# A change to a kernel

A Trainium2 kernel in raw Bass. Each change is traced through the code before it is run; then its result is given, and at the end why.

## The inputs

From the reference program:

~~~python
D_MODEL = 1024
BATCH = 1
SEQ = 512
DEPTH = 1
DEC_BATCH = 8
DEC_SEQ = 16
PAST_LEN = 1024
CHUNK = 64
CONV_W = 4
LRU_WIDTH = 1024
LRU_HEADS = 8
LRU_BLOCK = LRU_WIDTH // LRU_HEADS
LRU_C = 8.0
D_INNER = 2 * D_MODEL
SSD_HEAD_DIM = 64
SSD_HEADS = D_INNER // SSD_HEAD_DIM
SSD_GROUPS = 4
HEADS_PER_GROUP = SSD_HEADS // SSD_GROUPS
D_STATE = 128
SSD_CONV_DIM = D_INNER + 2 * SSD_GROUPS * D_STATE
N_BRANCH = 2
FFN_DIM = 2816
EPS = 1e-6
IN_COLS = 2 * LRU_WIDTH + D_INNER + SSD_CONV_DIM + SSD_HEADS + N_BRANCH * D_MODEL
kernel_name = 'hybrid_rglru_ssd_macaron_stream_step'
~~~

The reference program's inputs, by name, type and shape:

~~~text
x_prompt: float32 [1, 512, 1024]
x_sample: float32 [8, 16, 1024]
state_lru_conv: float32 [1, 8, 3, 1024]
state_lru_h: float32 [1, 8, 1024]
state_ssd_conv: float32 [1, 8, 3, 3072]
state_ssd_h: float32 [1, 8, 32, 64, 128]
norm_ffn1_g: float32 [1, 1024]
ffn1_w_up: float32 [1, 1024, 5632]
ffn1_w_down: float32 [1, 2816, 1024]
norm_mix_g: float32 [1, 1024]
w_in: float32 [1, 1024, 9248]
b_gate: float32 [1, 2048]
lru_conv_w: float32 [1, 4, 1024]
lru_conv_b: float32 [1, 1024]
lru_w_rg: float32 [1, 8, 128, 128]
lru_b_rg: float32 [1, 1024]
lru_w_ig: float32 [1, 8, 128, 128]
lru_b_ig: float32 [1, 1024]
lru_lambda: float32 [1, 1024]
ssd_conv_w: float32 [1, 4, 3072]
ssd_conv_b: float32 [1, 3072]
ssd_dt_bias: float32 [1, 32]
ssd_A_log: float32 [1, 32]
ssd_D: float32 [1, 32]
ssd_norm_g: float32 [1, 2048]
w_br_lru: float32 [1, 1024, 1024]
w_br_ssd: float32 [1, 2048, 1024]
w_out: float32 [1, 1024, 1024]
norm_ffn2_g: float32 [1, 1024]
ffn2_w_up: float32 [1, 1024, 5632]
ffn2_w_down: float32 [1, 2816, 1024]
norm_final_g: float32 [1024]
~~~

## The kernel

This version passes the check below. Parts that the changes do not touch are left out, as marked.

~~~python
from contextlib import ExitStack
import concourse.bass as bass
from concourse import mybir
F32 = mybir.dt.float32
F32R = mybir.dt.float32r
ACT = mybir.ActivationFunctionType
ALU = mybir.AluOpType
P = 128
D_MODEL = 1024
SEQ, DEC_B, DEC_L = 512, 8, 16
TOK = SEQ + DEC_B * DEC_L
HALF = TOK // 2
KT = D_MODEL // P
NT = TOK // P
FFN = 2816
FFN_GROUPS = [8, 8, 6]
HEADS, HD, NS = 32, 64, 128
GROUPS, HPG = 4, 8
PAIRS = HPG // 2
# ... lines 20 to 22 left out
HIST = 3
BLOCKS, BLOCK = TOK // DEC_L, HIST + DEC_L
LAST = SEQ // DEC_L - 1
TAIL = HIST * (1 + DEC_B)
EPS = 1e-6
# ... lines 28 to 56 left out
        before, beside, behind, sampled_unit, middle, after = FILL[g]
# ... lines 58 to 76 left out
U_AT, O_AT = {}, {}
U_OUT, O_OUT = U_GRP, O_GRP
for name, units, outs in mixer_order():
    U_AT[name], O_AT[name] = U_OUT, O_OUT
    U_OUT, O_OUT = U_OUT + units, O_OUT + outs
# ... lines 82 to 94 stand in the diff
LV = 11
LA_G2, LA_TR, LA_TI, LA_TG, LA_A, LA_T2, LA_A2, LA_SQ = range(1, 9)
LA = 8
# ... lines 98 to 105 left out
N_PARAMS, N_CONST = 19, 17
SEMAPHORES = """const xin0 xin1 xin2 xin3 xin4 params w_in0 w_in1 w_hi_done w_lo_done out_ready out_free
sq_clear sq_done sq_part sq_added sq_summed ln_ready rs_act rs_step xn_done xh_done xl_done ff_th ff_s ff_hi ff_lo start_v start_a g1_in w_part0 w_part1 w_part2 w_part_hi w_part_lo g1_mm g1_cp hist_mm vec_mm
# ... lines 109 to 115 stand in the diff
    return ap.rearrange("p (h c) -> p h c", h=2)
def sampled(ap):
    return ap.rearrange("p (b c) -> p b c", b=DEC_B)
def layer(nc, x_prompt, x_sample, state_lru_conv, state_lru_h, state_ssd_conv, state_ssd_h,
# ... lines 120 to 125 left out
    ctx = ExitStack()
    with ctx:
        def sb(stack, name, shape, dt=F32):
            return stack.enter_context(nc.sbuf_tensor(name, shape, dt))
        s = {n: ctx.enter_context(nc.semaphore(n)) for n in SEMAPHORES}
# ... lines 131 to 135 left out
        resid = sb(ctx, "resid", [P, KT, TOK])
# ... lines 137 to 141 left out
        ident = sb(ctx, "ident", [P, P])
        ones = sb(ctx, "ones", [P, P])
        le_mask = sb(ctx, "le_mask", [P, 2, P])
        gt_mask = sb(ctx, "gt_mask", [P, 2, P])
        gt_r = sb(ctx, "gt_r", [P, 2, P], F32R)
# ... lines 147 to 153 stand in the diff
        h0_lru = sb(ctx, "h0_lru", [P, KT, DEC_B])
        h_tail = sb(ctx, "h_tail", [P, KT, 1 + DEC_B])
        head_row = sb(ctx, "head_row", [P, 3, HEADS])
        eps_col = sb(ctx, "eps_col", [P, 1])
        ln_col = sb(ctx, "ln_col", [P, 1])
        squares = sb(ctx, "squares", [P, 2, TOK])
        rstd = sb(ctx, "rstd", [P, TOK])
        rtmp = sb(ctx, "rtmp", [P, TOK])
        rvar = sb(ctx, "rvar", [P, TOK])
# ... lines 163 to 166 left out
        with ExitStack() as sc:
# ... lines 168 to 175 left out
            ff_g = sb(sc, "ff_g", [P, TOK])
            ff_h = sb(sc, "ff_h", [P, TOK])
            with ExitStack() as first:
                hist_rows = sb(first, "hist_rows", [DEC_B * HIST, CONV_TILES * P])
# ... lines 180 to 189 stand in the diff
        acc_ssd = sb(mix, "acc_ssd", [P, KT, TOK])
        ext = sb(mix, "ext", [P, BLOCKS, BLOCK])
        gbuf = sb(mix, "gbuf", [P, TOK])
        dt_col = sb(mix, "dt_col", [P, NT, HEADS])
# ... lines 194 to 231 left out
        pu = [ctx.enter_context(nc.psum_tensor(f"pu{i}", [P, 2, 512], F32)) for i in range(2)]
        pn = [ctx.enter_context(nc.psum_tensor(f"pn{i}", [P, 2, 512], F32)) for i in range(2)]
        x_spill = nc.dram_tensor("x_spill", [P, KT * TOK], F32, kind="Internal").ap()
        e_spill = nc.dram_tensor("e_spill", [HEADS, TOK], F32, kind="Internal").ap()
# ... lines 236 to 238 left out
        def xft(g, k):
            return xf[:, k, :] if k < PAIRS else bc[:, g % 2, k - PAIRS, :]
        def xbc_tile(g, k):
# ... lines 242 to 247 stand in the diff
                (U_FFN2, O_FFN2, 22, ffn2_w_up[0], ffn2_w_down[0]))
        W_IN = w_in[0]
        h_src = state_ssd_h[0].rearrange("b (q two) p n -> q (two p) b n", two=2)
        h_dst = ssd_h_s[0].rearrange("b (q two) p n -> q (two p) b n", two=2)
# ... lines 252 to 258 left out
        def _(sp):
            def load(k, base, per, i, src, nk=KT, wide=False):
                side = (base + k) % 2
                if not (isinstance(i, int) and base + per * i + k < 2):
                    sp.wait_ge(s["w_lo_done"], per * i + (base + k - 1))
                dst = w_raw[:, side, 0:nk, :]
                if wide:
                    dst = w_raw[:, side, :, :].rearrange("p (k two) c -> p k (two c)", two=2)
                sp.dma_start(dst, src).then_inc(s[f"w_in{side}"], 16)
# ... lines 268 to 324 left out
            for r in range(4):
                load_branch(GROUPS - 1, r)
            with sp.Fori(0, KT // 2) as i:
                for k in range(2):
# ... lines 329 to 339 stand in the diff
            steps = [0]
            def chain(ins):
# ... lines 342 to 362 left out
            chain(pool.tensor_tensor(half_mask[:, :], seq_mask[:, 0:DEC_B // 2], seq_mask[:, DEC_B // 2:], ALU.add))
            assert steps[0] == N_CONST, steps
            rows = [(ssd_conv_w[0].rearrange("w (k p) -> (w k) p", p=P), 0, 0),
                    (ssd_conv_b[0].rearrange("(k p) -> k p", p=P), 0, V_SCB),
# ... lines 367 to 387 stand in the diff
            pool.memset(h_tail[:, 0, 0:1], 0.0).then_inc(s["htail_in"], 1)
            pool.wait_ge(s["htail_in"], 1)
# ... lines 390 to 393 left out
            def last_rows(n, c):
                pool.wait_ge(s["ext_in"], n * 4 + 4)
                dst = tail[:, bass.ds(c, 1), :].rearrange("p o (b w) -> p (o b) w", w=HIST)
                pool.tensor_copy(dst, ext[:, LAST:BLOCKS, DEC_L:BLOCK]).then_inc(s["tail_in"], 1)
# ... lines 398 to 404 left out
            def lru_tails(j):
                pool.wait_ge(s["lru_v"], j * LV + LV_SCAN)
                dst = h_tail[:, bass.ds(j, 1), :].rearrange("p o b -> p (o b)")
# ... lines 408 to 422 left out
            for g in range(GROUPS):
                def load_decay(t):
                    rows = e_spill[g * HPG:(g + 1) * HPG, t * P:(t + 1) * P].rearrange("(q two) c -> two q c", two=2)
# ... lines 426 to 479 left out
            pool.wait_ge(s["yn_lo_done"], GROUPS * PAIRS)
# ... lines 481 to 485 left out
            pool.dma_start(x_res[:, :, :].rearrange("p k t -> p (k t)"), x_spill).then_inc(s["reload"], 16)
            for m in range(2, KT):
                pool.wait_ge(s["ml_done"], m - 1)
                load_merge(m)
            pool.wait_ge(s["hs_out0"], GROUPS * 32)
            pool.wait_ge(s["hs_out1"], GROUPS * 32)
            pool.wait_ge(s["tail_cp"], TAIL_OUTS)
            pool.dma_start(lru_conv_p[0, 0], tail_rows[0:HIST, 0:D_MODEL]).then_inc(s["tails_out"], 16)
            pool.dma_start(ssd_conv_p[0, 0], tail_rows[0:HIST, D_MODEL:]).then_inc(s["tails_out"], 16)
            pool.dma_start(lru_conv_s[0].rearrange("b w c -> (b w) c"), tail_rows[HIST:TAIL, 0:D_MODEL]).then_inc(s["tails_out"], 16)
# ... lines 496 to 505 stand in the diff
                if not (isinstance(o, int) and o < 2):
                    pe.wait_ge(s["out_free"], o - 1)
            def products(dst, side, tiles, hi, lo, ready=None):
# ... lines 509 to 517 left out
                ins.then_inc(s["out_ready"], 1)
# ... lines 519 to 522 left out
            def norm_sum(sq_end):
                pe.wait_ge(s["sq_added"], sq_end)
# ... lines 525 to 550 left out
            def first_unit():
                open_out(O_FFN1)
                dst = out(O_FFN1)
# ... lines 554 to 657 left out
            for g in range(GROUPS):
# ... lines 659 to 686 left out
                def inner(t):
                    sv(t, SV_G)
                    for h in range(HPG):
                        r = HD * (h % 2)
                        ins = pe.matmul(pn[0][r:r + HD, 0, (h // 2) * P:(h // 2 + 1) * P], xd[:, h, :], lmat[:, h, :],
                                        start=True, stop=True)
                    ins.then_inc(s["ssd_p"], 1)
# ... lines 694 to 700 stand in the diff
                    scores(t)
                    fill(beside[t])
                    inner(t)
# ... lines 704 to 735 left out
                def new_states(qq):
                    for a in range(2):
# ... lines 738 to 740 left out
                        for b in range(2):
                            rows = slice(b * HD, (b + 1) * HD)
# ... lines 743 to 763 left out
            pe.wait_ge(s["rs_act"], 2 * (GROUPS + 1) + 1)
            pe.wait_ge(s["rs_step"], 4 * (GROUPS + 1) + 1)
            for a in range(TAIL_OUTS):
                if a >= 2:
                    pe.wait_ge(s["tail_cp"], a - 1)
                src, rows = (tail, TAIL) if a < 4 else (h_tail, 1 + DEC_B)
                for b in range(8):
                    ins = pe.transpose(pn[a % 2][0:rows, b // 4, (b % 4) * P:(b % 4 + 1) * P],
                                       src[:, 8 * (a % 4) + b, :], ident[:, :])
                ins.then_inc(s["tail_mm"], 1)
            with pe.Fori(0, KT // 2) as i:
                for k in range(2):
# ... lines 776 to 788 stand in the diff
                side = u % 2
                act.wait_ge(s[f"w_in{side}"], i * (8 * per) + 16 * (u // 2 + 1))
                act.activation(w_hi[:, side, :, :], w_raw[:, side, :, :], ACT.Copy).then_inc(s["w_hi_done"], 1)
            def take(u, o, per_u, per_o, i):
                act.wait_ge(s["out_ready"], i * per_o + (o + 1))
                cut_weights(u + 2, per_u, i)
            def square_tile(sq, side, src, dst=None):
                if not (isinstance(sq, int) and sq < 2):
                    act.wait_ge(s["sq_added"], sq - 1)
                act.activation(dst or squares[:, side, 0:src.shape[1]], src, ACT.Square).then_inc(s["sq_done"], 1)
            def norm_rstd(n, scale, tmp=rtmp[:, :]):
                act.activation(ln_col[:, :], eps_col[:, :], ACT.Ln).then_inc(s["ln_ready"], 1)
                act.wait_ge(s["ln_ready"], n + 1)
                act.wait_ge(s["sq_summed"], n + 1)
                act.activation(halves(tmp), pn[0][:, :, 0:HALF], ACT.Ln, scale=scale,
                               bias=eps_col[:, 0:1]).then_inc(s["rs_act"], 1)
                act.wait_ge(s["rs_act"], n * 2 + 1)
                act.activation(rstd[:, :], tmp, ACT.Exp, scale=-0.5).then_inc(s["rs_act"], 1)
            def norm_cut(xn0, count, hi):
                for k in range(count):
                    act.wait_ge(s["xn_done"], xn0 + (k + 1))
                    act.activation(hi[:, k, :], squares[:, k % 2, :], ACT.Copy).then_inc(s["xh_done"], 1)
            def ffn(u, o, ci, n_norm, mid_hi, final):
                norm_rstd(n_norm, 1.0 / D_MODEL)
                for gi, n, uu, ou, cc, ud, od in ffn_plan(u, o, ci):
                    def up_pair(i):
                        take(uu, ou, 2, 2, i)
                        act.wait_ge(s["out_free"], i * 2 + (ou + 1))
                        act.activation(ff_t[:, :], ff_g[:, :], ACT.Tanh, scale=0.5).then_inc(s["ff_th"], 1)
                        take(uu + 1, ou + 1, 2, 2, i)
                        act.wait_ge(s["out_free"], i * 2 + (ou + 2))
                        act.activation(feature_tile(mid_hi, i), ff_h[:, :], ACT.Copy).then_inc(s["ff_hi"], 1)
# ... lines 821 to 824 left out
                    if gi == 0 and not final:
                        lru_decay()
                    last = final and gi == len(FFN_GROUPS) - 1
# ... lines 828 to 836 stand in the diff
                act.activation(w_hi[:, 0, 2 * c:2 * c + 2, :], w_raw[:, 0, 2 * c:2 * c + 2, :], ACT.Copy).then_inc(
                    s["w_part_hi" if c < 3 else "w_hi_done"], 1)
            act.wait_ge(s["conv"], 1)
            act.activation(ln_col[:, :], eps_col[:, :], ACT.Square)
            for t in range(NT):
# ... lines 842 to 844 left out
                act.activation(squares[:, :, 0:512], x_rows[:, t, :].rearrange("p (b c) -> p b c", b=2), ACT.Square,
                               accum_out=xss[:, t:t + 1]).then_inc(s["sq_done"], 1)
            act.wait_ge(s["g1_cp"], 1)
            act.wait_ge(s["out_free"], NT)
            for k in range(KT):
                if k % 2 == 0:
                    cut_part(k // 2)
                act.activation(act_hi[:, k, :], resid[:, k, :], ACT.Copy, scale=g1[:, k:k + 1]).then_inc(s["xh_done"], 1)
# ... lines 853 to 864 left out
            def to_ext(o, n, dst, w, bias):
                pair = pu[o % 2][:, :, 0:HALF].rearrange("p h (b c) -> p h b c", c=DEC_L)
                half = BLOCKS // 2
# ... lines 868 to 910 left out
            act.activation(dt_e[:, :, :], dt_e[:, :, :], ACT.Exp, scale=-1.0).then_inc(s["dt_a"], 1)
            act.activation(head_row[:, 2, :], head_row[:, 1, :], ACT.Exp).then_inc(s["dt_a"], 1)
# ... lines 913 to 917 left out
            act.activation(da_hr[:, :, :], da_col[:, :, :], ACT.Copy).then_inc(s["dt_a"], 1)
            act.wait_ge(s["dt_p"], 2)
            act.activation(dd_col[:, :, :].rearrange("p t h -> p (t h)"), pn[1][:, 0, 0:NT * HEADS], ACT.Exp).then_inc(s["dt_a"], 1)
            act.activation(e_tot[:, :, :].rearrange("p t h -> p (t h)"), pn[1][:, 1, 0:(NT - 1) * HEADS], ACT.Exp).then_inc(s["dt_a"], 1)
            act.activation(e_col[:, :, :].rearrange("p t h -> p (t h)"), pn[1][:, 1, NT * HEADS:2 * NT * HEADS], ACT.Exp).then_inc(s["dt_a"], 1)
# ... lines 923 to 925 left out
            act.activation(e_row[:, SEQ:TOK], pn[0][0:HEADS, 1, 0:P], ACT.Copy).then_inc(s["dt_a"], 1)
            lru_head(3)
            with act.Fori(4, KT - 1) as j:
                lru_head(j)
# ... lines 930 to 935 stand in the diff
                take_mix(("gl", m))
                before = {3: 1, 4: 2, 5: 4, 6: 5, 7: 6}
                if m in before:
                    act.wait_ge(s[f"gl_out{before[m] % 2}"], 16 * (before[m] // 2 + 1))
                act.activation(halves(gl_buf[m]), out(O_AT["gl", m]), ACT.Tanh, scale=0.5,
                               bias=v(V_BG + m)).then_inc(s["gl_th"], 1)
            def lru_branch(m):
                take_mix(("bl", m))
# ... lines 944 to 956 stand in the diff
                take_mix(("z", g, q))
                if g:
                    act.wait_ge(s["yz"], (g - 1) * SQG + SQG)
                act.activation(halves(sz[:, q, :]), out(O_AT["z", g, q]), ACT.Tanh, scale=0.5).then_inc(s["z_th"], 1)
            def xbc(g, k):
                name = ("xb", g, k)
                n, c = XB_AT[name], xbc_tile(g, k)
                take_mix(name)
# ... lines 965 to 970 stand in the diff
                act.activation(rtmp[:, :], xft(g, k), ACT.Tanh).then_inc(s["xb_th"], 1)
            def branch(g, r):
                take_mix(("br", g, r), 1)
# ... lines 974 to 992 left out
            build_m(0, 0)
            for g in range(GROUPS):
# ... lines 995 to 1002 stand in the diff
                    act.wait_ge(s["ssd_p"], g * SP_GRP + SP * t + SP_CB)
                    act.activation(b_tok[:, :], pn[0][:, 1, 0:P], ACT.Copy).then_inc(s["ssd_a"], 1)
# ... lines 1005 to 1013 left out
                    if t == NT - 2:
                        act.wait_ge(s["hp_mm"], g + 1)
                        act.activation(hp_rows[:, :, :].rearrange("p q n -> p (q n)"), pn[1][:, 1, :], ACT.Copy).then_inc(s["hp_cp"], 1)
# ... lines 1017 to 1022 left out
                for q in range(PAIRS):
                    act.wait_ge(s["yz"], g * SQG + q + 1)
                    square_tile(SQ_GRP + g * SQG + q, q % 2, xf[:, q, 0:SEQ])
                fill(middle)
                for qq in range(2):
                    for a in range(2):
                        act.wait_ge(s["out_free"], O_AT["new", g, qq] + a + 1)
# ... lines 1030 to 1032 left out
                act.wait_ge(s["yz"], g * SQG + SQG)
                square_tile(SQ_GRP + g * SQG + PAIRS, 0, xf[:, 0:PAIRS, SEQ:TOK],
                            squares[:, 0, 0:PAIRS * P].rearrange("p (q c) -> p q c", q=PAIRS))
                fill(after)
# ... lines 1037 to 1046 stand in the diff
                act.wait_ge(s["mg_v"], m + 1)
                act.activation(act_hi[:, m, :], merged[:, m % 2, 0, :], ACT.Copy).then_inc(s["mh_done"], 1)
            def tail_out(a):
                act.wait_ge(s["tail_mm"], a + 1)
                dst, rows_ = (tail_rows[:, a * D_MODEL:(a + 1) * D_MODEL], TAIL) if a < 4 else (htail_rows[:, :], 1 + DEC_B)
                act.activation(dst.rearrange("p (b c) -> p b c", b=2), pn[a % 2][0:rows_, :, :], ACT.Copy).then_inc(s["tail_cp"], 1)
# ... lines 1053 to 1061 left out
            with act.Fori(0, KT // 2) as i:
                for k in range(2):
                    take(U_OUT + k, O_OUT + k, 2, 2, i)
                    act.wait_ge(s["out_free"], i * 2 + (O_OUT + k + 1))
                    square_tile(i * 2 + (SQ_FFN2 + k), k, feature_tile(resid, i * 2 + k))
                    act.activation(feature_tile(h_hi, i * 2 + k), feature_tile(resid, i * 2 + k), ACT.Copy,
# ... lines 1068 to 1081 stand in the diff
                return dve.scalar_tensor_tensor(out=dst, in0=a, scalar=scalar, in1=b, op0=op0, op1=op1)
            def cut_weights(u, per, i):
                side = u % 2
                dve.wait_ge(s["w_hi_done"], i * per + (u + 1))
                dve.tensor_tensor(w_lo[:, side, :, :], w_raw[:, side, :, :], w_hi[:, side, :, :].bitcast(F32),
                                  ALU.subtract).then_inc(s["w_lo_done"], 1)
            def take(u, o, per_u, per_o, i, ahead=True):
                if ahead:
                    cut_weights(u + 2, per_u, i)
                dve.wait_ge(s["out_ready"], i * per_o + (o + 1))
            def clear_sum(n):
                dve.memset(rvar[:, :], 0.0).then_inc(s["sq_clear"], 1)
                dve.wait_ge(s["sq_clear"], n + 1)
            def add_square(sq, side, n=TOK):
# ... lines 1096 to 1108 stand in the diff
                step(4, stt(r, t, 1.5, r, ALU.add, ALU.mult))
            def norm(n, xh0, src, count, scale, gain, hi, lo):
                norm_scale(n, scale)
# ... lines 1112 to 1116 left out
                for k in range(count):
# ... lines 1118 to 1120 left out
                    stt(squares[:, k % 2, :], src[:, k, :], v(gain(k)), r, ALU.mult, ALU.mult).then_inc(s["xn_done"], 1)
                for k in range(count - 2, count):
                    rest(k)
            def ffn(u, o, ci, n_norm, mid_hi, mid_lo, final):
                norm_scale(n_norm, 1.0 / D_MODEL)
                dve.wait_ge(s["rs_step"], n_norm * 4 + 4)
                for gi, n, uu, ou, cc, ud, od in ffn_plan(u, o, ci):
                    def up_pair(i):
                        take(uu, ou, 2, 2, i)
                        dve.tensor_tensor(halves(ff_g[:, :]), halves(rstd[:, :]), out(ou), ALU.mult).then_inc(s["out_free"], 1)
                        dve.wait_ge(s["ff_th"], i + (cc + 1))
                        stt(ff_a[:, :], ff_t[:, :], 1.0, ff_g[:, :], ALU.add, ALU.mult).then_inc(s["ff_s"], 1)
# ... lines 1133 to 1136 left out
                        dve.tensor_tensor(halves(ff_h[:, :]), halves(ff_a[:, :]), out(ou + 1), ALU.mult).then_inc(s["out_free"], 1)
# ... lines 1138 to 1146 left out
                        lru_decay()
                    last = final and gi == len(FFN_GROUPS) - 1
                    def down(i, k, ahead=True):
# ... lines 1150 to 1159 stand in the diff
                    if last:
                        for k in range(2):
                            down(KT // 2 - 1, k, False)
            def chained(name, base, ins, j):
                ins.then_inc(s[name], 1)
                dve.wait_ge(s[name], base + j)
            def lru_decay():
# ... lines 1167 to 1177 left out
                chained("start_v", 0, dve.tensor_scalar(lru_c[:, :], lt[7], -4.0, None, ALU.mult), 9)
                for n, (a, b) in enumerate(((V_SCW, V_SCB + 24), (V_BR, V_BI + KT), (V_SNG, V_BG + 2 * KT))):
                    chained("start_v", 0, dve.tensor_scalar(vec[:, a:b], vec[:, a:b], 0.5, None, ALU.mult), 10 + n)
            def first_rows():
# ... lines 1182 to 1190 stand in the diff
            dve.wait_ge(s["const"], 2)
            for t in range(NT):
                dve.wait_ge(s["out_ready"], t + 1)
                dve.tensor_copy(resid[:, :, t * P:(t + 1) * P].rearrange("p (b k) t -> p b k t", b=2),
                                pu[t % 2][:, :, :].rearrange("p b (k t) -> p b k t", k=4)).then_inc(s["out_free"], 1)
                dve.wait_ge(s["sq_done"], SQ_X + t + 1)
                dve.tensor_scalar(rvar[:, t * P:(t + 1) * P], ident[:, :], xss[:, t:t + 1], None,
                                  ALU.mult).then_inc(s["sq_added"], 1)
            dve.wait_ge(s["out_free"], NT)
# ... lines 1200 to 1275 left out
            dve.tensor_copy(halves(dt_raw[:, :]), out(O_DT)[0:HEADS]).then_inc(s["out_free"], 1)
# ... lines 1277 to 1297 left out
            with dve.Fori(4, KT - 1) as j:
                lru_head(j)
# ... lines 1300 to 1305 stand in the diff
                dve.tensor_scalar(gl_buf[m], gl_buf[m], 1.0, None, ALU.add).then_inc(s["out_free"], 1)
            def lru_branch(m):
                take_mix(("bl", m))
# ... lines 1309 to 1317 stand in the diff
                stt(halves(sz[:, q, :]), halves(sz[:, q, :]), 1.0, out(O_AT["z", g, q]), ALU.add, ALU.mult).then_inc(s["out_free"], 1)
            def branch_out(g, r, m):
                o = O_AT["br", g, r] + m
                if m == 1:
                    cut_weights(U_AT["br", g, r] + 2, 0, 0)
                dve.wait_ge(s["out_ready"], o + 1)
                acc = acc_ssd[:, 2 * r + m, :]
                n = (g - 1) * KT + 2 * r + m
                if g == 0:
                    dve.wait_ge(s["rs_step"], 4 * 2 + 4)
                    dve.tensor_tensor(halves(acc), halves(rstd[:, :]), out(o), ALU.mult).then_inc(s["out_free"], 1)
                elif g < GROUPS - 1:
# ... lines 1330 to 1333 left out
                    dve.tensor_tensor(halves(br_t), halves(rstd[:, :]), out(o), ALU.mult).then_inc(s["out_free"], 1)
                    dve.wait_ge(s["out_free"], o + 1)
                    dve.tensor_tensor(acc, acc, br_t, ALU.add).then_inc(s["br_s"], 1)
                else:
                    dve.wait_ge(s["br_s"], n - KT + 1)
                    dve.tensor_tensor(halves(acc), halves(acc), out(o), ALU.add).then_inc(s["out_free"], 1)
# ... lines 1340 to 1342 left out
            def xbc_taps(g, k):
# ... lines 1344 to 1346 left out
                convolve(xft(g, k), KT + n, 0, 0, O_AT[name], c + V_SCW, 24)
            def xbc_silu(g, k):
                dve.wait_ge(s["xb_th"], XB_AT["xb", g, k] + 1)
# ... lines 1350 to 1356 stand in the diff
            lru_gate(0)
            lru_split(KT - 1)
            xbc(0, 4)
            xbc(0, 5)
            for g in range(GROUPS):
# ... lines 1362 to 1372 left out
                def per_head(ap):
                    return ap.unsqueeze(2).to_broadcast([P, HPG, HD])
# ... lines 1375 to 1382 stand in the diff
                    done(dve.tensor_tensor(cbm[:, :], pn[0][:, 1, P:2 * P], le_mask[:, t // (NT - 1), :], ALU.mult))
                    x_tok = pn[0][:, 0, :].rearrange("p (h d) -> p h d", h=HPG)
# ... lines 1385 to 1448 left out
                        dve.tensor_tensor(hv, hv, pu[o % 2][:, :, :], ALU.add).then_inc(s["out_free"], 1)
# ... lines 1450 to 1476 left out
                dve.wait_ge(s["sq_done"], SQ_GRP + g * SQG + SQG)
                sampled_sum = rvar[:, SEQ:TOK]
                for q in range(PAIRS):
                    ins = dve.tensor_tensor(sampled_sum, sampled_sum, squares[:, 0, q * P:(q + 1) * P], ALU.add)
# ... lines 1481 to 1483 left out
                    else:
                        ins.then_inc(s["sq_added"], 1)
                fill(after)
                if g == GROUPS - 1:
                    break
                for q in range(PAIRS):
# ... lines 1490 to 1499 stand in the diff
                                  ALU.subtract).then_inc(s["yn_lo_done"], 1)
            for q in range(PAIRS):
                if q >= 2:
                    split_last(q - 2)
# ... lines 1504 to 1509 stand in the diff
                dve.wait_ge(s["mh_done"], k + 1)
                dve.tensor_tensor(act_lo[:, k, :], merged[:, k % 2, 0, :], act_hi[:, k, :].bitcast(F32),
                                  ALU.subtract).then_inc(s["ml_done"], 1)
            for r in range(4):
                for m in range(2):
# ... lines 1515 to 1520 left out
                    dve.wait_ge(s["out_free"], O_AT["br", GROUPS - 1, r] + m + 1)
                    dve.tensor_tensor(gate, gate, acc_ssd[:, k, :], ALU.mult).then_inc(s["mg_b"], 1)
                    dve.wait_ge(s["mg_b"], k + 1)
                    dve.tensor_tensor(part, part, gate, ALU.add).then_inc(s["mg_v"], 1)
            merged_lo(KT - 1)
            dve.wait_ge(s["reload"], 16)
            dve.wait_ge(s["ml_done"], KT)
            clear_sum(1 + GROUPS)
            with dve.Fori(0, KT // 2) as i:
                for k in range(2):
                    take(U_OUT + k, O_OUT + k, 2, 2, i)
                    stt(halves(feature_tile(resid, i * 2 + k)), out(O_OUT + k), 0.5,
                        halves(feature_tile(x_res, i * 2 + k)), ALU.mult, ALU.add).then_inc(s["out_free"], 1)
                    add_square(i * 2 + (SQ_FFN2 + k), k)
# ... lines 1535 to 1556 stand in the diff
        'ssd_conv_w', 'ssd_conv_b', 'ssd_dt_bias', 'ssd_A_log', 'ssd_D', 'ssd_norm_g',
        'w_br_lru', 'w_br_ssd', 'w_out', 'norm_ffn2_g', 'ffn2_w_up', 'ffn2_w_down', 'norm_final_g']
_OUTS = [(1, SEQ, D_MODEL), (DEC_B, DEC_L, D_MODEL),
# ... lines 1560 to 1577 left out
~~~

## The check

Each version is built for the chip and then run in the instruction-level simulator with its race detector on. The run must end, and the outputs must be finite and agree with the reference within bounds. A version can fail by a data race, a semaphore race, a deadlock, NaN or inf, wrong values, a read of memory that it has not written, or a refusal by the build. The simulator fills memory that was never written with NaN and refuses most reads of bytes that still belong to an earlier tile.

## Change 1, to the kernel above

~~~diff
--- before.py
+++ after.py
@@ -82,13 +82,14 @@
 U_FFN2, O_FFN2 = U_OUT + KT, O_OUT + KT
 U_END, O_FIN = U_FFN2 + FFN_UNITS, O_FFN2 + FFN_UNITS
 TAIL_OUTS = 5
-NORM_AT = PAIRS - 1
+NORM_AT = 2
 XB_AT = {name: n for n, name in enumerate(name for name in U_AT if name[0] == "xb")}
 V_SCW, V_SCB, V_LCB = 0, 96, 120
 V_LCW, V_BR, V_BI, V_LAM, V_NF1, V_NMIX, V_NF2, V_SNG, V_BG = (128 + x for x in (0, 32, 40, 48, 56, 64, 72, 80, 96))
-V_SET1 = 112
+V_NFIN = 128 + 112
+V_SET1, V_END = 120, 248
 SQG = PAIRS + 1
-SQ_X, SQ_MIX, SQ_GRP, SQ_FFN2 = 0, NT, NT + KT, NT + KT + GROUPS * SQG
+SQ_X, SQ_MIX, SQ_GRP, SQ_FFN2, SQ_FIN = 0, NT, NT + KT, NT + KT + GROUPS * SQG, NT + 2 * KT + GROUPS * SQG
 XH_FFN1, XH_MIX, XH_FFN2 = 0, KT, 2 * KT
 XN_MIX = 0
 LV_P, LV_Q, LV_LA, LV_IX, LV_V, LV_U0, LV_AH, LV_U1, LV_A0, LV_SCAN, LV_Y = range(1, 12)
@@ -109,7 +110,7 @@
 hist_in ext_in conv tail_in wg_in gates_mm lru_v lru_a htail_in spill e_out es_in0 es_in1 yl_hi_done yl_lo_done
 dt_v dt_a dt_p gtr xb_th xb_out z_th m_built ht_zero ssd_p ssd_a ssd_v bseq
 h0_in0 h0_in1 hs_step hs_out0 hs_out1 hp_mm hp_cp hp_out yz yn_hi_done yn_lo_done br_s gl_th gl_out0 gl_out1 gs_th gs_out
-ma_in0 ma_in1 mg_b mg_v mh_done ml_done reload tail_mm tail_cp tails_out gfin fin_a fin_v y_dma""".split()
+ma_in0 ma_in1 mg_b mg_v mh_done ml_done reload tail_mm tail_cp tails_out gfin fin_a fin_v y_a y_v y_dma""".split()
 def feature_tile(buf, i):
     return buf[:, bass.ds(i, 1), :].rearrange("p o n -> p (o n)")
 def halves(ap):
@@ -147,7 +148,8 @@
         seq_mask = sb(ctx, "seq_mask", [P, DEC_B])
         half_mask = sb(ctx, "half_mask", [P, DEC_B // 2])
         d_skip = sb(ctx, "d_skip", [P, GROUPS * PAIRS])
-        vec = sb(ctx, "vec", [P, 240])
+        d_row = sb(ctx, "d_row", [P, HEADS])
+        vec = sb(ctx, "vec", [P, V_END])
         lam_t = sb(ctx, "lam_t", [P, 8, KT])
         lru_c = sb(ctx, "lru_c", [P, KT])
         tail = sb(ctx, "tail", [P, CONV_TILES, TAIL])
@@ -180,10 +182,9 @@
                 h0_rows = sb(first, "h0_rows", [DEC_B, D_MODEL])
                 vec_rows = sb(first, "vec_rows", [P, 2, P])
                 g1_rows = sb(first, "g1_rows", [KT, P])
-            g_fin = sb(sc, "g_fin", [P, D_MODEL])
-            y_out = sb(sc, "y_out", [P, 2, D_MODEL])
+            g_fin = sb(sc, "g_fin", [P, KT, P])
+            y_out = sb(sc, "y_out", [P, NT, D_MODEL])
             fin = sb(sc, "fin", [P, 8, NT])
-        y_sq = squares[:, :, 0:512]
         mix = ExitStack()
         with ExitStack() as lru:
             yl_hi = sb(lru, "yl_hi", [P, KT, TOK], F32R)
@@ -242,6 +243,7 @@
             return g * PAIRS + k if k < PAIRS else g + 16 + 4 * (k - PAIRS)
         def v(col, n=1):
             return vec[:, bass.ds(col, n)]
+        fin_at = (pn[1], pu[O_FIN % 2], pu[(O_FIN + 1) % 2], pn[1], pu[O_FIN % 2])
         def out(o):
             return pu[o % 2][:, :, 0:HALF]
         FFNS = ((U_FFN1, O_FFN1, 0, ffn1_w_up[0], ffn1_w_down[0]),
@@ -329,11 +331,9 @@
                     load(k, U_OUT, 2, i, cols(w_out[0], i * 256 + k * P))
             load_ffn(*FFNS[1], False)
             for t in range(NT):
-                sp.wait_ge(s["out_free"], O_FIN + t + 1)
+                sp.wait_ge(s["y_v" if t % 2 else "y_a"], t // 2 + 1)
                 dst = y_prompt[0, t * P:(t + 1) * P, :] if t < NT - 1 else y_sample.rearrange("b l d -> (b l) d")
-                sp.dma_start(dst, y_out[:, t % 2, :]).then_inc(s["y_dma"], 16)
-                if t < NT - 1:
-                    sp.wait_ge(s["y_dma"], 16 * (t + 1))
+                sp.dma_start(dst, y_out[:, t, :]).then_inc(s["y_dma"], 16)
             sp.wait_ge(s["y_dma"], 16 * NT)
         @block.gpsimd
         def _(pool):
@@ -367,21 +367,17 @@
                     (lru_conv_b[0].rearrange("(k p) -> k p", p=P), 0, V_LCB),
                     (lru_conv_w[0].rearrange("w (k p) -> (w k) p", p=P), 1, V_LCW - 128)]
             for w, c in ((lru_b_rg, V_BR), (lru_b_ig, V_BI), (lru_lambda, V_LAM), (norm_ffn1_g, V_NF1),
-                         (norm_mix_g, V_NMIX), (norm_ffn2_g, V_NF2), (ssd_norm_g, V_SNG), (b_gate, V_BG)):
+                         (norm_mix_g, V_NMIX), (norm_ffn2_g, V_NF2), (ssd_norm_g, V_SNG), (b_gate, V_BG),
+                         (norm_final_g.rearrange("(o d) -> o d", o=1), V_NFIN)):
                 rows.append((w[0].rearrange("(k p) -> k p", p=P), 1, c - 128))
             for src, t, r in rows:
                 pool.dma_start(vec_rows[r:r + src.shape[0], t, :], src).then_inc(s["params"], 16)
             pool.dma_start(hist_rows[:, 0:D_MODEL], state_lru_conv[0].rearrange("b w c -> (b w) c")).then_inc(s["params"], 16)
             pool.dma_start(hist_rows[:, D_MODEL:], state_ssd_conv[0].rearrange("b w c -> (b w) c")).then_inc(s["params"], 16)
             pool.dma_start(h0_rows[:, :], state_lru_h[0]).then_inc(s["params"], 16)
-            for c, w in enumerate((ssd_dt_bias, ssd_A_log)):
-                pool.dma_start(head_row[:, c, :], w.to_broadcast([P, HEADS])).then_inc(s["params"], 16)
-            with nc.allow_non_contiguous_dma(reason="one number per head"):
-                by_pair = ssd_D[0].rearrange("(q two) -> two q", two=2)
-                for two in range(2):
-                    pool.dma_start(d_skip[two * HD:(two + 1) * HD, :],
-                                  by_pair[two:two + 1].to_broadcast([HD, GROUPS * PAIRS])).then_inc(s["params"], 16)
-            assert len(rows) + 7 == N_PARAMS
+            for dst, w in ((head_row[:, 0, :], ssd_dt_bias), (head_row[:, 1, :], ssd_A_log), (d_row[:, :], ssd_D)):
+                pool.dma_start(dst, w.to_broadcast([P, HEADS])).then_inc(s["params"], 16)
+            assert len(rows) + 6 == N_PARAMS
             pool.wait_ge(s["out_free"], O_DT)
             pool.dma_start(x_spill, resid[:, :, :].rearrange("p k t -> p (k t)")).then_inc(s["spill"], 16)
             pool.memset(ext[:, 0, 0:HIST], 0.0).then_inc(s["hist_in"], 1)
@@ -496,10 +492,7 @@
             pool.dma_start(ssd_conv_s[0].rearrange("b w c -> (b w) c"), tail_rows[HIST:TAIL, D_MODEL:]).then_inc(s["tails_out"], 16)
             pool.dma_start(lru_h_p[0], htail_rows[0:1, :]).then_inc(s["tails_out"], 16)
             pool.dma_start(lru_h_s[0], htail_rows[1:1 + DEC_B, :]).then_inc(s["tails_out"], 16)
-            pool.wait_ge(s["out_free"], O_FFN2)
-            pool.dma_start(g_fin[:, :], norm_final_g.rearrange("(o d) -> o d", o=1).to_broadcast([P, D_MODEL])).then_inc(s["gfin"], 16)
             pool.wait_ge(s["tails_out"], 96)
-            pool.wait_ge(s["gfin"], 16)
         @block.tensor
         def _(pe):
             def open_out(o):
@@ -694,7 +687,7 @@
                 before, beside, behind, sampled_unit, middle, after = FILL[g]
                 for k in range(PAIRS):
                     mix_unit(("xb", g, k), act_hi, act_lo)
-                    if g and k == NORM_AT:
+                    if g and k == NORM_AT - 1:
                         norm_sum(SQ_GRP + g * SQG)
                 fill(before)
                 for t in range(NT - 1):
@@ -776,13 +769,32 @@
                     unit(U_OUT + k, O_OUT + k, 2, 2, i, act_hi, act_lo,
                          ready=("mh_done", "ml_done", 0, 0) if k == 0 else None)
             ffn(U_FFN2, O_FFN2, 22, h_hi, h_lo, act_hi, act_lo, XH_FFN2, last_sum, lambda: None)
+            def to_rows(t, k):
+                return pe.matmul(fin_at[t][:, k // 4, (k % 4) * P:(k % 4 + 1) * P], resid[:, k, t * P:(t + 1) * P], g_fin[:, k, :],
+                                 start=True, stop=True)
+            pe.wait_ge(s["gfin"], 1)
+            pe.wait_ge(s["out_free"], O_FIN - 1)
+            for t in range(2):
+                for k in range(KT - 1):
+                    to_rows(t, k)
             pe.wait_ge(s["out_free"], O_FIN)
+            for t in range(2):
+                to_rows(t, KT - 1).then_inc(s["out_ready"], 1)
+            for k in range(KT):
+                ins = to_rows(2, k)
+            ins.then_inc(s["out_ready"], 1)
+            pe.wait_ge(s["sq_added"], SQ_FIN + KT)
             for t in range(NT):
-                o = O_FIN + t
-                open_out(o)
-                for k in range(KT):
-                    ins = pe.transpose(pu[o % 2][:, k // 4, (k % 4) * P:(k % 4 + 1) * P], resid[:, k, t * P:(t + 1) * P], ident[:, :])
-                ins.then_inc(s["out_ready"], 1)
+                ins = pe.matmul(pn[0][:, 0, t:t + 1], rvar[:, t * P:(t + 1) * P], ones[:, 0:1], start=True, stop=True)
+            ins.then_inc(s["sq_summed"], 1)
+            pe.wait_ge(s["y_a"], 1)
+            for k in range(KT):
+                ins = to_rows(3, k)
+            ins.then_inc(s["out_ready"], 1)
+            pe.wait_ge(s["y_v"], 1)
+            for k in range(KT):
+                ins = to_rows(4, k)
+            ins.then_inc(s["out_ready"], 1)
         @block.scalar
         def _(act):
             def cut_weights(u, per, i):
@@ -828,9 +840,14 @@
                     with act.Fori(0, KT // 2 - (1 if last else 0)) as i:
                         for k in range(2):
                             take(ud + k, od + k, 2, 2, i)
-                            if gi == len(FFN_GROUPS) - 1 and not final:
+                            if gi == len(FFN_GROUPS) - 1:
                                 act.wait_ge(s["out_free"], i * 2 + (od + k + 1))
-                                square_tile(i * 2 + (SQ_MIX + k), k, feature_tile(resid, i * 2 + k))
+                                square_tile(i * 2 + ((SQ_FIN if final else SQ_MIX) + k), k, feature_tile(resid, i * 2 + k))
+                    if last:
+                        act.activation(ln_col[:, :], eps_col[:, :], ACT.Sqrt).then_inc(s["ln_ready"], 1)
+                        for k in range(KT - 2, KT):
+                            act.wait_ge(s["out_free"], od + k + 1)
+                            square_tile(SQ_FIN + k, k % 2, resid[:, k, :])
             act.dma_start(g1_rows[:, :], norm_ffn1_g[0].rearrange("(k p) -> k p", p=P)).then_inc(s["g1_in"], 16)
             def cut_part(c):
                 act.wait_ge(s[f"w_part{c}" if c < 3 else "w_in0"], 16)
@@ -930,6 +947,10 @@
             lru_head(KT - 1, True)
             def take_mix(name, extra=0):
                 take(U_AT[name], O_AT[name] + extra, 0, 0, 0)
+            def ready_mix(name):
+                act.wait_ge(s["out_ready"], O_AT[name] + 1)
+            def cut_behind(name):
+                cut_weights(U_AT[name] + 2, 0, 0)
             def freed(name):
                 act.wait_ge(s["out_free"], O_AT[name] + 1)
             def lru_gate(m):
@@ -944,13 +965,14 @@
                 freed(("bl", m))
                 act.dma_start(gate_spill[m, :, 0:TOK], gl_buf[m]).then_inc(s[f"gl_out{m % 2}"], 16)
             def ssd_gate(m):
-                take_mix(("gs", m))
+                ready_mix(("gs", m))
                 if m:
                     act.wait_ge(s["gs_out"], 16 * m)
                 else:
                     act.wait_ge(s["gl_out1"], 16 * 4)
                 act.activation(halves(gbuf[:, :]), out(O_AT["gs", m]), ACT.Tanh, scale=0.5,
                                bias=v(V_BG + KT + m)).then_inc(s["gs_th"], 1)
+                cut_behind(("gs", m))
                 freed(("gs", m))
                 act.dma_start(gate_spill[m, :, TOK:2 * TOK], gbuf[:, :]).then_inc(s["gs_out"], 16)
             def silu_z(g, q):
@@ -965,6 +987,8 @@
                 if g and k < PAIRS:
                     act.wait_ge(s["yn_lo_done"], (g - 1) * PAIRS + k + 1)
                 to_ext(O_AT[name], KT + n, xft(g, k), c + V_SCW + HIST * 24, c + V_SCB)
+                if g and k == NORM_AT:
+                    norm_rstd(g + 1, 0.25 / 512, squares[:, 1, :])
                 act.wait_ge(s["conv"], 2 * (KT + n + 1) + 1)
                 if n:
                     act.wait_ge(s["xb_out"], n)
@@ -995,8 +1019,6 @@
                 before, beside, behind, sampled_unit, middle, after = FILL[g]
                 for k in range(PAIRS):
                     xbc(g, k)
-                    if g and k == NORM_AT:
-                        norm_rstd(g + 1, 0.25 / 512, squares[:, 1, :])
                 fill(before[:1])
                 held = before[1:]
                 for t in range(NT):
@@ -1037,10 +1059,11 @@
                 if g < GROUPS - 1:
                     for q in range(PAIRS):
                         act.activation(yn_hi[:, q, :], xf[:, q, :], ACT.Copy, scale=v(V_SNG + g * PAIRS + q)).then_inc(s["yn_hi_done"], 1)
+            norm_rstd(GROUPS + 1, 0.25 / 512)
             ssd_gate(6)
-            norm_rstd(GROUPS + 1, 0.25 / 512)
-            ssd_gate(7)
             for q in range(PAIRS):
+                if q == 2:
+                    ssd_gate(7)
                 act.wait_ge(s["xn_done"], KT + q + 1)
                 act.activation(yn_hi[:, q, :], squares[:, q % 2, :], ACT.Copy).then_inc(s["yn_hi_done"], 1)
             def merged_split(m):
@@ -1068,14 +1091,13 @@
                                    scale=v(i * 2 + (V_NF2 + k))).then_inc(s["xh_done"], 1)
             ffn(U_FFN2, O_FFN2, 22, 2 + GROUPS, act_hi, True)
             act.wait_ge(s["tails_out"], 96)
-            for t in range(NT):
+            act.wait_ge(s["fin_v"], 1)
+            act.activation(fin[:, 2, :], fin[:, 1, :], ACT.Sqrt).then_inc(s["fin_a"], 1)
+            for t in range(0, NT, 2):
                 act.wait_ge(s["out_ready"], O_FIN + t + 1)
-                if t:
-                    act.wait_ge(s["fin_a"], 2 * t - 1)
-                act.activation(y_sq, pu[(O_FIN + t) % 2][:, :, :], ACT.Square,
-                               accum_out=fin[:, 0, t:t + 1]).then_inc(s["fin_a"], 1)
-                act.wait_ge(s["fin_v"], 6 * t + 1)
-                act.activation(fin[:, 2, t:t + 1], fin[:, 1, t:t + 1], ACT.Sqrt).then_inc(s["fin_a"], 1)
+                act.wait_ge(s["fin_v"], 6)
+                act.activation(y_out[:, t, :].rearrange("p (b c) -> p b c", b=2), fin_at[t][:, :, :], ACT.Copy,
+                               scale=fin[:, 5, t:t + 1]).then_inc(s["y_a"], 1)
         @block.vector
         def _(dve):
             def stt(dst, a, scalar, b, op0, op1):
@@ -1096,13 +1118,15 @@
                 dve.wait_ge(s["sq_done"], sq + 1)
                 dve.tensor_tensor(rvar[:, 0:n], rvar[:, 0:n], squares[:, side, 0:n], ALU.add).then_inc(s["sq_added"], 1)
                 dve.wait_ge(s["sq_added"], sq + 1)
-            def norm_scale(n, scale, t=rtmp[:, :]):
+            def norm_scale(n, scale, t=rtmp[:, :], between=None):
                 var, r = rvar[:, :], rstd[:, :]
                 def step(j, ins):
                     ins.then_inc(s["rs_step"], 1)
                     dve.wait_ge(s["rs_step"], n * 4 + j)
                 dve.wait_ge(s["rs_act"], n * 2 + 1)
                 step(1, dve.tensor_scalar(halves(var), pn[0][:, :, 0:HALF], -0.5 * scale, -0.5 * EPS, ALU.mult, ALU.add))
+                if between:
+                    between()
                 dve.wait_ge(s["rs_act"], n * 2 + 2)
                 step(2, dve.tensor_tensor(t, var, r, ALU.mult))
                 step(3, dve.tensor_tensor(t, t, r, ALU.mult))
@@ -1150,10 +1174,10 @@
                         take(ud + k, od + k, 2, 2, i, ahead)
                         r = halves(feature_tile(resid, i * 2 + k))
                         stt(r, out(od + k), 0.25, r, ALU.mult, ALU.add).then_inc(s["out_free"], 1)
-                        if gi == len(FFN_GROUPS) - 1 and not final:
-                            add_square(i * 2 + (SQ_MIX + k), k)
-                    if gi == len(FFN_GROUPS) - 1 and not final:
-                        clear_sum(0)
+                        if gi == len(FFN_GROUPS) - 1:
+                            add_square(i * 2 + ((SQ_FIN if final else SQ_MIX) + k), k)
+                    if gi == len(FFN_GROUPS) - 1:
+                        clear_sum(GROUPS + 2 if final else 0)
                     with dve.Fori(0, KT // 2 - (1 if last else 0)) as i:
                         for k in range(2):
                             down(i, k)
@@ -1182,9 +1206,12 @@
                 dve.wait_ge(s["hist_mm"], 1)
                 dve.tensor_copy(tail[:, :, HIST:TAIL].rearrange("p (b c) w -> p b c w", b=2),
                                 pn[1][:, :, 0:384].rearrange("p b (c w) -> p b c w", c=16))
+                for two in range(2):
+                    half = slice(two * HD, (two + 1) * HD)
+                    dve.tensor_copy(d_skip[half, :], d_row[half, two::2])
                 dve.wait_ge(s["vec_mm"], 1)
                 dve.tensor_copy(h0_lru[:, :, :].rearrange("p k b -> p (k b)"), pn[0][:, 1, 0:KT * DEC_B])
-                chained("start_v", 0, dve.tensor_copy(vec[:, :], pn[0][:, 0, 0:240]), 1)
+                chained("start_v", 0, dve.tensor_copy(vec[:, :], pn[0][:, 0, 0:V_END]), 1)
             dve.memset(eps_col[:, :], EPS).then_inc(s["conv"], 1)
             dve.wait_ge(s["g1_mm"], 1)
             dve.tensor_copy(g1[:, :], pn[1][:, 0, 0:KT]).then_inc(s["g1_cp"], 1)
@@ -1300,6 +1327,10 @@
             lru_head(KT - 1, True)
             def take_mix(name, extra=0):
                 take(U_AT[name], O_AT[name] + extra, 0, 0, 0)
+            def ready_mix(name):
+                dve.wait_ge(s["out_ready"], O_AT[name] + 1)
+            def cut_behind(name):
+                cut_weights(U_AT[name] + 2, 0, 0)
             def lru_gate(m):
                 take_mix(("gl", m))
                 dve.wait_ge(s["gl_th"], m + 1)
@@ -1309,9 +1340,10 @@
                 dve.wait_ge(s["out_free"], O_AT["gl", m] + 1)
                 dve.tensor_tensor(halves(gl_buf[m]), halves(gl_buf[m]), out(O_AT["bl", m]), ALU.mult).then_inc(s["out_free"], 1)
             def ssd_gate(m):
-                take_mix(("gs", m))
+                ready_mix(("gs", m))
                 dve.wait_ge(s["gs_th"], m + 1)
                 dve.tensor_scalar(gbuf[:, :], gbuf[:, :], 1.0, None, ALU.add).then_inc(s["out_free"], 1)
+                cut_behind(("gs", m))
             def silu_z(g, q):
                 take_mix(("z", g, q))
                 dve.wait_ge(s["z_th"], g * PAIRS + q + 1)
@@ -1350,7 +1382,10 @@
                 stt(xft(g, k), rtmp[:, :], 1.0, xft(g, k), ALU.add, ALU.mult).then_inc(s["xb_out"], 1)
             def xbc(g, k):
                 xbc_taps(g, k)
-                xbc_silu(g, k)
+                if g and k == NORM_AT:
+                    norm_scale(g + 1, 0.25 / 512, squares[:, 1, :], lambda: xbc_silu(g, k))
+                else:
+                    xbc_silu(g, k)
             def fill(names):
                 for name in names:
                     {"z": silu_z, "br": branch, "gl": lru_gate, "bl": lru_branch, "gs": ssd_gate, "xb": xbc}[name[0]](*name[1:])
@@ -1375,8 +1410,6 @@
                 heads = slice(g * HPG, (g + 1) * HPG)
                 for k in range(PAIRS):
                     xbc(g, k)
-                    if g and k == NORM_AT:
-                        norm_scale(g + 1, 0.25 / 512, squares[:, 1, :])
                 def scores(t):
                     sp_(t, SP_CB)
                     sa(t, SA_BT)
@@ -1490,10 +1523,9 @@
                     dve.wait_ge(s["yn_hi_done"], g * PAIRS + q + 1)
                     stt(yn_lo[:, q, :], xf[:, q, :], v(V_SNG + g * PAIRS + q), yn_hi[:, q, :].bitcast(F32),
                         ALU.mult, ALU.subtract).then_inc(s["yn_lo_done"], 1)
-            ssd_gate(6)
             norm_scale(GROUPS + 1, 0.25 / 512)
             dve.wait_ge(s["rs_step"], 4 * (GROUPS + 1) + 4)
-            ssd_gate(7)
+            ssd_gate(6)
             def split_last(q):
                 dve.wait_ge(s["yn_hi_done"], (GROUPS - 1) * PAIRS + q + 1)
                 dve.tensor_tensor(yn_lo[:, q, :], squares[:, q % 2, :], yn_hi[:, q, :].bitcast(F32),
@@ -1504,6 +1536,8 @@
                     dve.wait_ge(s["yn_lo_done"], (GROUPS - 1) * PAIRS + q - 1)
                 stt(squares[:, q % 2, :], xf[:, q, :], v(V_SNG + (GROUPS - 1) * PAIRS + q), rstd[:, :],
                     ALU.mult, ALU.mult).then_inc(s["xn_done"], 1)
+                if q == 1:
+                    ssd_gate(7)
             for q in (2, 3):
                 split_last(q)
             def merged_lo(k):
@@ -1535,22 +1569,24 @@
                     dve.wait_ge(s["xh_done"], i * 2 + (XH_FFN2 + k + 1))
                     stt(feature_tile(h_lo, i * 2 + k), feature_tile(resid, i * 2 + k), v(i * 2 + (V_NF2 + k)),
                         feature_tile(h_hi, i * 2 + k).bitcast(F32), ALU.mult, ALU.subtract).then_inc(s["xl_done"], 1)
+            for k in range(KT):
+                ins = dve.tensor_scalar(g_fin[:, k, :], ident[:, :], v(V_NFIN + k), None, ALU.mult)
+            ins.then_inc(s["gfin"], 1)
             ffn(U_FFN2, O_FFN2, 22, 2 + GROUPS, act_hi, act_lo, True)
-            dve.wait_ge(s["gfin"], 16)
-            for t in range(NT):
-                f = [fin[:, k, t:t + 1] for k in range(8)]
-                dve.wait_ge(s["fin_a"], 2 * t + 1)
-                chained("fin_v", 6 * t, dve.tensor_scalar(f[1], f[0], 1.0 / D_MODEL, EPS, ALU.mult, ALU.add), 1)
-                dve.wait_ge(s["fin_a"], 2 * t + 2)
-                chained("fin_v", 6 * t, dve.reciprocal(f[3], f[2]), 2)
-                chained("fin_v", 6 * t, dve.tensor_tensor(f[4], f[1], f[3], ALU.mult), 3)
-                chained("fin_v", 6 * t, dve.tensor_tensor(f[4], f[4], f[3], ALU.mult), 4)
-                chained("fin_v", 6 * t, dve.tensor_scalar(f[4], f[4], -0.5, 1.5, ALU.mult, ALU.add), 5)
-                chained("fin_v", 6 * t, dve.tensor_tensor(f[5], f[3], f[4], ALU.mult), 6)
-                if t >= 2:
-                    dve.wait_ge(s["y_dma"], 16 * (t - 1))
-                stt(y_out[:, t % 2, :].rearrange("p (b c) -> p b c", b=2), pu[(O_FIN + t) % 2][:, :, :], f[5],
-                    g_fin[:, :].rearrange("p (b c) -> p b c", b=2), ALU.mult, ALU.mult).then_inc(s["out_free"], 1)
+            f = [fin[:, k, :] for k in range(8)]
+            dve.wait_ge(s["tails_out"], 96)
+            dve.wait_ge(s["sq_summed"], GROUPS + 4)
+            chained("fin_v", 0, dve.tensor_scalar(f[1], pn[0][:, 0, 0:NT], 1.0 / D_MODEL, EPS, ALU.mult, ALU.add), 1)
+            dve.wait_ge(s["fin_a"], 1)
+            chained("fin_v", 0, dve.reciprocal(f[3], f[2]), 2)
+            chained("fin_v", 0, dve.tensor_tensor(f[4], f[1], f[3], ALU.mult), 3)
+            chained("fin_v", 0, dve.tensor_tensor(f[4], f[4], f[3], ALU.mult), 4)
+            chained("fin_v", 0, dve.tensor_scalar(f[4], f[4], -0.5, 1.5, ALU.mult, ALU.add), 5)
+            chained("fin_v", 0, dve.tensor_tensor(f[5], f[3], f[4], ALU.mult), 6)
+            for t in range(1, NT, 2):
+                dve.wait_ge(s["out_ready"], O_FIN + t + 1)
+                dve.tensor_scalar(y_out[:, t, :].rearrange("p (b c) -> p b c", b=2), fin_at[t][:, :, :], fin[:, 5, t:t + 1], None,
+                                  ALU.mult).then_inc(s["y_v"], 1)
 _INS = ['x_prompt', 'x_sample', 'state_lru_conv', 'state_lru_h', 'state_ssd_conv', 'state_ssd_h',
         'norm_ffn1_g', 'ffn1_w_up', 'ffn1_w_down', 'norm_mix_g', 'w_in', 'b_gate',
         'lru_conv_w', 'lru_conv_b', 'lru_w_rg', 'lru_b_rg', 'lru_w_ig', 'lru_b_ig', 'lru_lambda',
~~~

### Trace

**1. Hunks in order.**
- Constants: `NORM_AT` 3→2, `V_NFIN` = 240, `V_SET1` 120, `V_END` 248, `SQ_FIN` = 41.
- Semaphores `y_a`, `y_v` added.
- New `d_row`; `vec` widens to 248 columns.
- `g_fin` becomes [P, 8, 128]; `y_out` holds 5 tiles instead of 2; `y_sq` goes.
- `fin_at` = (pn[1], pu[a], pu[b], pn[1], pu[a]), a = `O_FIN % 2`.
- SP: stores wait on `y_a`/`y_v`; the `y_dma` waits between stores go.
- Pool: `norm_final_g` joins `rows`; two `d_skip` DMAs become one into `d_row`; the `g_fin` DMA and its `out_free`, `gfin` waits go.
- PE: `norm_sum` at k = 1; final matmuls with `g_fin`, token sums into pn[0].
- ACT: final squares, dummy Sqrt into `ln_col`, `ssd_gate` reordered, `norm_rstd` moved into `xbc`, even output tiles.
- DVE: `between` hook, final `add_square` and `clear_sum(6)`, `d_skip` copies, `ssd_gate` reordered, `g_fin` built, final chain, odd tiles.

**2. Counts.** `rows` has 4 + 9 = 13 entries, and 13 + 6 = 19 = `N_PARAMS`. Set 1 held rows up to 96 + 16 = 112; the new rows are 112..119, matching `V_SET1` = 120 and `V_END` = 248. `SQ_FFN2` = 5 + 8 + 20 = 33, so `SQ_FIN` = 41 continues it and the last value is 49. `clear_sum`: the FFN2 one is n = 5, the new one n = 6, met by the seventh memset. `sq_summed`: `norm_rstd(6)` waits for 7, and the new increment gives 8 = `GROUPS + 4`.

**3. `d_row` read.** The copies follow `wait_ge(hist_mm, 1)`. The PE wait on `params` behind `hist_mm` is in lines left out. `d_row[half, two::2]` is [64, 16] starting at partition 0 or 64, same as the output: legal. The copies carry no increment but precede the chained `start_v` copy.

**4. Space.** `y_out` grows from 8 to 20 KiB, in `sc` after `first` closes. `hist_rows` alone was 32 × 128 × 4 = 16 KiB in that region, with `h0_rows` 4 KiB more. The total cannot be formed.

**5. Moved group norm, g = 1, k = 2.** PE: `norm_sum` follows unit xb(1,1) and needs `sq_added` ≥ 18, raised at the end of group 0. ACT: `to_ext`, then `norm_rstd(2)` gives `rs_act` 5 and 6, then the `conv` wait, then Tanh into `rtmp`. DVE: taps, `rs_act` ≥ 5, step 1, `xbc_silu` (waits `xb_th`), `rs_act` ≥ 6. Is there a cycle? ACT's Tanh needs only DVE's taps, which come first; none forms. The norm uses `squares[:, 1]` and the silu `rtmp`, so the two do not meet. Both read pn[0], but DVE's read waits for `rs_act` 5, the Ln's completion. Does Exp overwrite `rstd` under a `branch_out` reader? DVE's reads of group 0's fills precede its `sq_added` 18, which gates `sq_summed`.

**6. Tail reorder.** ACT runs `norm_rstd(5)`, gs6, q0, q1, gs7, q2, q3. DVE runs `norm_scale(5)`, gs6, q0, q1, gs7, `split_last(0)`, q2. ACT's `freed(gs6)` is met by DVE's gs6, which needs only `gs_th` 7. ACT q0 and q1 are met by DVE's q0 and q1, issued before DVE blocks on `gs_th` 8. DVE's `cut_behind(gs7)` needs `w_hi_done` from ACT's `cut_behind`, issued before `freed`. That weight load needs only `w_lo_done` of the previous cut. `norm_rstd(5)` now precedes gs6 on ACT; PE's place for `norm_sum` against gs6 is left out, but two cut units and two pu slots let PE finish gs6 and gs7 unaided.

**7. `cut_behind`.** The cut of unit u+2 still follows `out_ready` of unit u, which frees that `w_hi` side. Cut order and counts are unchanged.

**8. `g_fin` written by DVE.** The removed pool DMA waited for `out_free` ≥ `O_FFN2` because `g_fin` overlays mixer memory. DVE now writes it after its w_out loop, whose stt instructions raise `out_free` to `O_FFN2` and are waited on inside `add_square`. It also passed `reload` and `ml_done`. Does it overlay `tail_rows`, still read by `tails_out` DMAs? The old pool code issued its DMA before waiting `tails_out` 96, with identical bytes (4 KiB, same place in `sc`), so those ranges were disjoint.

**9. `y_out` and `fin`.** `fin` moves 12 KiB. Both ACT and DVE wait `tails_out` ≥ 96 before the first write to either, which closes an overlay with the tail rows.

**10. Final matmuls.** t = 0 writes pn[1], t = 1 writes pu[a]. Outputs `O_FIN - 2` and `O_FIN - 1` used pu[a] and pu[b]. `out_free` ≥ `O_FIN - 1` means down tile 6 is done: pu[a] is free and `resid` tiles 0..6 are final. k = 7 and t = 2 (pu[b]) wait for `O_FIN`. pn[1]'s last readers are `tail_out` on ACT, long before the FFN2 chain. Each matmul has `start=True, stop=True` on disjoint columns; the Trainium skill's page "PSUM — Partial Sum Buffer" states that the first flag clears bits, not data, so neighbours survive. t = 3 rewrites pn[1] after `y_a` ≥ 1, ACT's read of t = 0. t = 4 rewrites pu[a] after `y_v` ≥ 1, DVE's read of t = 1. `out_ready` runs `O_FIN` + 1..5 in tile order.

**11. Token sums.** The matmul writes pn[0] columns 0..4 after `sq_added` ≥ 49. Earlier readers in norm 6 are behind `rs_step` 28. lhsT `rvar` [128,128] with `ones[:, 0:1]` gives per-token sums over partitions: correct. It is an fp32 matmul with one column; the Trainium skill does not say this is refused. `clear_sum(6)` follows `rs_step` ≥ 28, which is past the last use of `rvar` as `var`.

**12. Final squares.** ACT for k = 6: `out_free` ≥ od + 7, then `sq_added` ≥ 46 before reusing side 0. DVE's `down(3, 0)` calls `add_square(47)`, waiting `sq_done` 48, which ACT gives. ACT and PE both only read `resid` in SBUF.

**13. Dummy Sqrt.** It writes `ln_col`, last written by the Ln in `norm_rstd(6)`, which ACT waited for with `ln_ready` ≥ 7. The new increment to 8 has no waiter and follows that wait.

**14. Final chain and stores.** DVE gives `fin_v` 1; ACT's Sqrt gives `fin_a` 1; DVE reaches 6; ACT copies t = 0, 2, 4 and DVE t = 1, 3, from different PSUM tensors at any time and into different tiles of `y_out`. SP waits: t = 0 `y_a` 1, t = 1 `y_v` 1, t = 2 `y_a` 2, t = 3 `y_v` 2, t = 4 `y_a` 3. Five DMAs share `y_dma`, but the only wait is the full 80. The value is resid × gain × rstd, as before.

**15. Forecast.** No printed line yields a certain fault. The riskiest new accesses are DVE's early write of `g_fin`, closed by its own position behind `out_free` = `O_FFN2`, and the enlarged `y_out`, closed by the `tails_out` ≥ 96 waits. Residual risks are the unseen `params` wait before the `d_row` read and SBUF space. A pass is expected.

Verdict before the run: it passes the check (chance of passing: 66 in 100).

### Result

The version passed the check. It also gave the right result on a Trainium2 chip.

## Why change 1 passed

A near version failed with a data race:

~~~text
PsumBankConflict: PSUM bank conflict (core 0): PE WRITE(pn0) and the earlier DVE READ(pn0) both use PSUM bank 4, partitions 0-31, and nothing orders them: the earlier instruction is DVE instruction #1348 and engine PE is only synchronized with DVE instructions through #1347.
Prior Instruction I-13189 : DVE TensorScalarPtr wait:S[sq_summed]>=7 out=[dt.float32@fin_set+5:[[40, 128], [1, 5]]] in=[dt.float32@pn0_set:[[1024, 128], [1, 5]], 0.0009765625, 0.000001] op0=AluOpType.mult reverse0=False op1=AluOpType.add reverse1=False apply_transpose=False is_tensor_scalar_addr=False is_scalar_tensor_tensor=False is_tensor_tensor_scan=False negate_second_output=False  update:S[fin_v]++1
[cut]
~~~

From that version to this one:

~~~diff
--- before.py
+++ after.py
@@ -1576,5 +1576,5 @@
             f = [fin[:, k, :] for k in range(8)]
             dve.wait_ge(s["tails_out"], 96)
-            dve.wait_ge(s["sq_summed"], GROUPS + 3)
+            dve.wait_ge(s["sq_summed"], GROUPS + 4)
             chained("fin_v", 0, dve.tensor_scalar(f[1], pn[0][:, 0, 0:NT], 1.0 / D_MODEL, EPS, ALU.mult, ALU.add), 1)
             dve.wait_ge(s["fin_a"], 1)
~~~

The tightest place is DVE's first read of the token sums. PE writes `pn[0][:, 0, t:t + 1]` after `sq_added` ≥ `SQ_FIN + KT` = 49 and increments `sq_summed` on the last matmul. `norm_rstd(n, ...)` waits for `sq_summed` ≥ n + 1, and the FFN2 norm is n = `2 + GROUPS` = 6, so the count already stands at 7. The new increment makes 8, and `dve.wait_ge(s["sq_summed"], GROUPS + 4)` asks for exactly that. The Trainium skill's page "PSUM — Partial Sum Buffer" states that matmuls complete in program order, so the one increment covers all five.

The near version waited for `GROUPS + 3` = 7, which the FFN2 norm had already met. The message shows it: I-13189 carries `wait:S[sq_summed]>=7`, reads 5 columns of `pn0_set`, scales by 0.0009765625 (1/1024) and writes `fin_set+5`, which is `f[1]`. The message names a PE write of `pn0` in bank 4, and the line of that instruction is cut. The token-sum matmuls are the only printed PE writes of `pn[0]` after the FFN2 norm.

The rule comes from the message and from that same page: two engines on one bank and quadrant need a semaphore between them. On a chip the near version would risk a collision or a read of old sums (not run).

The trace in hindsight. Step 2 decided it: "the new increment gives 8 = `GROUPS + 4`". Step 15 ranked other accesses as riskier.

Step 5 is false twice. "ACT's Tanh needs only DVE's taps": it also waits `xb_out` ≥ n, raised by the previous silu. "DVE's reads of group 0's fills precede its `sq_added` 18": `fill(after)` follows that increment, and `branch_out` for g = 0 reads `rstd` after `rs_step` ≥ 12. Step 6, "needs only `gs_th` 7": `ready_mix` also waits `out_ready`.

Steps 3, 4, 6 (PE's order) and 10 (last readers of `pn[1]`) rested on left-out lines. The pass settles SBUF space, the ordering of the `d_row` read and the one-column fp32 matmul.

To carry over. When a change adds a new increment to a semaphore that earlier phases already count, total every earlier increment and check that the new wait value is first reached by the new instruction. One too low lets the PSUM reader run unordered against the matmul that fills the bank.
